# A change to a kernel

A Trainium2 kernel in Tile for eight cores. Each change is traced through the code before it is run; then its result is given, and at the end why.

## The inputs

From the reference program:

~~~python
D_MODEL = 2048
BATCH = 1
SEQ = 512
DEPTH = 1
N_META = 16
CHUNK = 64
N_HEADS_A = 8
HEAD_DIM_K = 128
HEAD_DIM_V = 128
QK_DIM = N_HEADS_A * HEAD_DIM_K
V_DIM = N_HEADS_A * HEAD_DIM_V
CONV_K = 4
POOL_WINDOWS = (2, 4, 8, 16)
N_POOL_GROUPS = 4
POOL_GROUP_DIM = 256
POOL_DIM = N_POOL_GROUPS * POOL_GROUP_DIM
FFN_DIM = -(-(8 * D_MODEL) // (3 * 256)) * 256
RMS_EPS = 1e-6
L2_EPS = 1e-6
IN_SIZES = (QK_DIM, QK_DIM, V_DIM, V_DIM, N_HEADS_A, N_HEADS_A, POOL_DIM, D_MODEL, D_MODEL)
IN_DIM = QK_DIM * 2 + V_DIM * 2 + N_HEADS_A * 2 + POOL_DIM + D_MODEL * 2
kernel_name = 'hybrid_gated_deltanet_multiscale_pool_block'
_drawn_inputs = setup_float32
def setup_float32(seed: int = 0) -> dict:
    key = jax.random.key(0)
    ks = jax.random.split(key, 20)
    f32 = jnp.float32
    nrm = lambda k, shape, scale: jax.random.normal(k, shape, f32) * scale
    gain = lambda k, shape: 1.0 + 0.02 * jax.random.normal(k, shape, f32)
    dt_init = jnp.exp(jax.random.uniform(ks[5], (DEPTH, N_HEADS_A), f32, np.log(1e-3), np.log(1e-1)))
    return {
        'x': nrm(ks[0], (BATCH, SEQ, D_MODEL), 1.0),
        'meta_tokens': nrm(ks[1], (N_META, D_MODEL), 1.0),
        'norm_mix_w': gain(ks[2], (DEPTH, D_MODEL)),
        'w_in': nrm(ks[3], (DEPTH, D_MODEL, IN_DIM), D_MODEL ** -0.5),
        'conv_w': nrm(ks[4], (DEPTH, CONV_K, 2 * QK_DIM + V_DIM), CONV_K ** -0.5),
        'a_log': jnp.log(jax.random.uniform(ks[6], (DEPTH, N_HEADS_A), f32, 1.0, 16.0)),
        'dt_bias': dt_init + jnp.log(-jnp.expm1(-dt_init)),
        'o_norm_w': gain(ks[7], (DEPTH, HEAD_DIM_V)),
        'w_proj_a': nrm(ks[8], (DEPTH, V_DIM, D_MODEL), V_DIM ** -0.5),
        'pool_w': nrm(ks[9], (DEPTH, N_POOL_GROUPS, POOL_GROUP_DIM, POOL_GROUP_DIM), POOL_GROUP_DIM ** -0.5),
        'pool_scale': gain(ks[10], (DEPTH, POOL_DIM)),
        'w_proj_b': nrm(ks[11], (DEPTH, POOL_DIM, D_MODEL), POOL_DIM ** -0.5),
        'w_out': nrm(ks[12], (DEPTH, D_MODEL, D_MODEL), D_MODEL ** -0.5),
        'norm_ffn_w': gain(ks[13], (DEPTH, D_MODEL)),
        'w_ffn_gate': nrm(ks[14], (DEPTH, D_MODEL, FFN_DIM), D_MODEL ** -0.5),
        'w_ffn_up': nrm(ks[15], (DEPTH, D_MODEL, FFN_DIM), D_MODEL ** -0.5),
        'w_ffn_down': nrm(ks[16], (DEPTH, FFN_DIM, D_MODEL), FFN_DIM ** -0.5),
        'norm_final_w': gain(ks[17], (D_MODEL,)),
    }
def setup_float32(seed=0):
    import zlib
    import numpy as np
    out = dict(_drawn_inputs(seed))
    spreads = {}
    factors = {'norm_mix_w': 3.821,
     'o_norm_w': 27.66,
     'pool_scale': 22.708,
     'norm_ffn_w': 14.935,
     'norm_final_w': 7.997}
    for name, (base, spread) in spreads.items():
        noise = np.random.default_rng([zlib.crc32(name.encode()), seed]).standard_normal(out[name].shape)
        drawn = base * np.exp(spread * noise) if base else spread * noise
        out[name] = __import__('jax').numpy.asarray(drawn.astype(out[name].dtype))
    for name, factor in factors.items():
        out[name] = (out[name] * factor).astype(out[name].dtype)
    return out
def setup_inputs():
    return {k: jnp.asarray(v).astype(jnp.bfloat16) for k, v in setup_float32(0).items()}
~~~

## The kernel

This version passes the check below. Parts that the changes do not touch are left out, as marked.

~~~python
import numpy as np
import ml_dtypes
import concourse.bass as bass
from concourse import mybir
BF = mybir.dt.bfloat16
F32 = mybir.dt.float32
OP = mybir.AluOpType
AF = mybir.ActivationFunctionType
ET = mybir.EngineType
GROUPS = [list(range(8))]
C3 = ("core_a", "core_b", "hbm")
def input_shard_spec():
    return {
        "x": (None, C3, None),
        "a_log": (None, C3),
        "dt_bias": (None, C3),
        "w_proj_a": (None, None, C3),
        "w_proj_b": (None, None, C3),
        "w_out": (None, None, C3),
        "pool_w": (None, ("core_a", "core_b"), None, "hbm"),
        "pool_scale": (None, C3),
        "norm_ffn_w": (None, C3),
        "norm_final_w": (C3,),
        "w_ffn_gate": (None, None, C3),
        "w_ffn_up": (None, None, C3),
        "w_ffn_down": (None, None, C3),
    }
def _consts():
    bf = ml_dtypes.bfloat16
    i = np.arange(128)[:, None]
    j = np.arange(128)[None, :]
    ident = (i == j).astype(np.float32)
    masks = []
    for l in range(7):
        b = 1 << l
        masks.append(((i // (2 * b) == j // (2 * b)) & ((i // b) % 2 == 1) & ((j // b) % 2 == 0)).astype(np.float32))
    up = (i <= j).astype(np.float32)
    mt = np.where(i <= j, 0.0, -1e30).astype(np.float32)
    ms = np.where(j < i, 0.0, 1e30).astype(np.float32)
    cb = np.stack([ident, np.ones((128, 128), np.float32)] + masks + [mt, ms], axis=1).astype(bf)
    cf = np.stack([up, mt, ms, ident, np.ones((128, 128), np.float32)], axis=1).astype(np.float32)
    pw = np.zeros((4, 128, 3, 128), np.float32)
    s = np.arange(128)[:, None]
    t = np.arange(128)[None, :]
    for g in range(4):
        win = 2 << g
        pw[g, :, 0] = ((s <= t) & (t - s < win)) / win - (s == t)
        pw[g, :, 1] = ((t + 128 - s) < win) / win
        sm = np.arange(16)[:, None]
        pw[g, :16, 2] = ((t + 16 - sm) < win) / win
    return cb, cf, pw.astype(bf)
def _spec():
    t = {}
    def a(name, shape, dt, b, d):
        t[name] = (shape, dt, b, d)
    a("cb", [11, 128], BF, 0, 9)
    a("cf", [5, 128], F32, 0, 8)
    a("epst", [4], F32, 0, 9)
    a("xm", [2048], BF, 0, 3)
    a("sq", [2048], BF, 0, 1)
    a("ss", [4], F32, 0, 1)
    a("wn", [16], BF, 0, 1)
    a("warm", [512], BF, 0, 1)
    a("wnr", [128], BF, 0, 0)
    a("of32", [128], F32, 0, 1)
    a("diagf", [64], F32, 0, 1)
    a("rsb", [64], F32, 0, 1)
    a("rbx", [8, 64], F32, 0, 5)
    a("rt", [4], F32, 0, 3)
    a("rtj", [128], F32, 0, 3)
    a("zr", [512], BF, 4, 4)
    a("diag", [16], BF, 0, 1)
    a("hm", [16, 16], BF, 0, 4)
    for j in range(4):
        a(f"hx{j}", [4, 64], BF, 0, 1)
        a(f"hn{j}", [8, 4, 64], BF, 0, 5)
        a(f"hc{j}", [4, 8, 64], BF, 1, 2)
    a("xg", [8, 256], BF, 0, 4)
    a("w_k", [16, 128], BF, 0, 2)
    a("w_q", [16, 128], BF, 0, 2)
    a("w_v", [16, 128], BF, 0, 4)
    a("w_vp", [16, 144], BF, 0, 2)
    a("cw", [3, 4], BF, 0, 4)
    a("dg", [12, 128], BF, 1, 4)
    a("w_z", [16, 128], BF, 1, 4)
    a("w_g0", [16, 256], BF, 0, 1)
    a("w_g1", [16, 256], BF, 2, 5)
# ... lines 88 to 108 left out
    a("vm", [128], BF, 2, 5)
    a("pS", [4, 128], BF, 1, 3)
    a("pm", [128], BF, 1, 3)
    a("ab", [5, 2], F32, 0, 3)
    a("sk", [528], BF, 2, 3)
    a("sqq", [512], BF, 2, 5)
    for n in ("af",):
        a(n, [2], F32, 1, 3)
    a("nega", [1], F32, 1, 3)
    for n in ("t1", "t2", "gg", "beta", "gc", "gl", "eg", "ekd", "egl", "beg", "nke", "r2", "br2", "rr"):
        a(n, [5], F32, 1, 5)
    a("gB", [5, 128], F32, 1, 2)
    a("dT", [4, 128], F32, 2, 2)
    a("dS", [4, 128], F32, 2, 2)
    a("gbs", [4, 128], F32, 2, 2)
# ... lines 124 to 161 left out
    for h in range(2):
# ... lines 163 to 177 left out
        a(f"sst{h}", [2], F32, 7, 8)
        a(f"st{h}", [8, 2], F32, 6, 8)
        a(f"rs{h}", [2], F32, 8, 8)
        a(f"dgr{h}", [2, 128], F32, 8, 8)
        a(f"rbc{h}", [256], F32, 8, 8)
        a(f"tail{h}", [8, 256], BF, 6, 9)
        a(f"tt{h}", [4, 256], BF, 8, 9)
        for i in range(5):
            a(f"act{h}{i}", [8, 256], BF, 6, 9)
    for i in range(3):
        a(f"gs{i}", [256], F32, 8, 8)
        a(f"sg{i}", [256], BF, 8, 8)
        a(f"us{i}", [256], BF, 8, 8)
        a(f"ac{i}", [256], BF, 8, 8)
    for n in range(4):
        a(f"fs{n}", [258], BF, 9, 9)
# ... lines 194 to 199 left out
def _pack(spec):
    size = {n: -(-int(np.prod(s)) * (4 if dt == F32 else 2) // 32) * 32 for n, (s, dt, b, d) in spec.items()}
    off = {}
    for n in sorted(spec, key=lambda n: (-size[n], spec[n][2])):
# ... lines 204 to 210 left out
        off[n] = p
    return off, size, max(off[n] + size[n] for n in off)
def kernel(tc, ins, outs):
    nc = tc.nc
    out = outs[0]
    cb_np, cf_np, pw_np = _consts()
    cb_d = nc.inline_tensor(cb_np, name="cbconst")
    cf_d = nc.inline_tensor(cf_np, name="cfconst")
    pw_d = nc.inline_tensor(pw_np, name="pwconst")
    V, S, P, G, SY = nc.vector, nc.scalar, nc.tensor, nc.gpsimd, nc.sync
    SYNC = mybir.DependencyInfo(mybir.DependencyClass.Sync, mybir.DependencyReason.DATA)
# ... lines 222 to 228 left out
    ):
        tiles = {}
        def T(name, parts=128):
            if name not in tiles:
                shape, dt, b, d = spec[name]
                tiles[name] = pool.tile([parts] + shape, dt, offset=offs_[name], name="t_" + name)
            return tiles[name]
        def ps(shape, tag, dt=F32):
            nb = {"a": 3, "b": 2, "c": 2, "d": 1}[tag]
            return psum.tile(shape, dt, tag=tag, bufs=nb, name="ps" + tag)
        def mm(o, l, r, st, sp):
            return P.matmul(o, lhsT=l, rhs=r, start=st, stop=sp)
        def after(inst, dep):
            tc.add_manual_dep(inst.ins, dep.ins.name, SYNC, reason="queue order")
            return inst
        xm = T("xm", 80)
        cb, cf, wn = T("cb"), T("cf"), T("wn")
        ident, ones = cb[:, 0, :], cb[:, 1, :]
        sq, ss, hm, xg = T("sq", 80), T("ss", 80), T("hm"), T("xg", 64)
        diag, diagf, rsb, rbx, of32 = T("diag", 80), T("diagf", 64), T("rsb"), T("rbx"), T("of32", 64)
        hx = [T(f"hx{j}") for j in range(4)]
        hn = [T(f"hn{j}") for j in range(4)]
        SY.dma_start(out=xm[0:64], in_=ins["x"][0])
        cc1 = tc.collective(replica_groups=GROUPS, shared_outs=[t[:] for t in hn] + [xg[:], rbx[:]], sems=6, stream="hn")
        cc = cc1.__enter__()
        wnr = T("wnr", 16)
        S.dma_start(out=cb[:, 0:2], in_=cb_d[:, 0:2, :])
        S.dma_start(out=wnr[:], in_=ins["norm_mix_w"][0].rearrange("(k p) -> k p", p=128))
        S.preload_act_table_set("natural_log_exp_and_others")
        warm = T("warm")
        V.memset(warm[:], 0.0)
        def warmup(n):
            pwm = ps([128, 512], "b")
            for _ in range(n):
                mm(pwm[:], warm[:, 0:128], warm[:], True, True)
        pid = SY.partition_id()
        vpid = V.partition_id()
        win = ins["w_in"][0].rearrange("(k p) n -> p k n", p=128)
        def wload(dst, col, n, ks=slice(0, 16)):
            return SY.dma_start(out=dst, in_=win[:, ks, bass.ds(pid * n + col, n)])
        w_g = [T("w_g0"), T("w_g1")]
        wload(w_g[0][:, 0:8], 5136 + 2048, 256, slice(0, 8))
        SY.dma_start(out=xm[64:80], in_=ins["meta_tokens"][:, :])
        epst = T("epst")
        for i, v in enumerate([1e-6, 1.28e-10, 1.0]):
            G.memset(epst[:, i:i + 1], v)
        G.memset(of32[:], 1.0)
        e6, eq, e1 = epst[:, 0:1], epst[:, 1:2], epst[:, 2:3]
        gpid = G.partition_id()
        pre = {}
        for nm in "kqv":
            pre[nm] = T("pre" + nm)
            G.memset(pre[nm][:, 0:3], 0.0)
        ab = T("ab")
        G.memset(ab[:], 0.0)
        warmup(6)
        pwn = ps([128, 16], "d", BF)
        P.transpose(pwn[:], wnr[:], cb[0:16, 0, 0:16])
        V.tensor_copy(wn[:], pwn[:])
        S.activation(sq[0:64], xm[0:64], AF.Square, accum_out=ss[0:64, 0:1])
        S.activation(ss[0:64, 1:2], ss[0:64, 0:1], AF.Ln, scale=1.0 / 2048, bias=e6[0:64])
        S.activation(ss[0:64, 1:2], ss[0:64, 1:2], AF.Exp, scale=-0.5)
        hx_i = []
        for j in range(4):
            pt = ps([128, 4, 64], "a", BF)
            for k in range(4):
                P.transpose(pt[:, k], xm[0:64, (4 * j + k) * 128:(4 * j + k + 1) * 128], cb[0:64, 0, 0:64])
            wv = wn[:, 4 * j:4 * j + 4].unsqueeze(2)
            hx_i.append(V.tensor_tensor(hx[j][:], pt[:], wv.to_broadcast([128, 4, 64]), op=OP.mult))
            cc.remote_dma_broadcast_einops(
                hn[j][:].rearrange("p r k t -> p r (k t)"), hx[j][:].rearrange("p k t -> p (k t)"),
                remote_sem=cc.sems[j], repeat="R p f -> S p R f")
        warmup(3)
        V.tensor_scalar(diagf[:], cb[0:64, 0, 0:64], ss[0:64, 1:2], None, op0=OP.mult)
        prs = ps([128, 64], "c")
        mm(prs[:], of32[:], diagf[:], True, True)
        V.tensor_copy(rsb[:], prs[:])
        cc.remote_dma_broadcast_einops(rbx[:], rsb[:], remote_sem=cc.sems[5], repeat="R p f -> S p R f")
        warmup(2)
        cc.remote_dma_broadcast_einops(xg[:], xm[0:64, :], remote_sem=cc.sems[4], rearrange="R p (S c) -> S p R c")
        cc.wait_inc(cc.sems[4], 16, acquire=[xg[:]])
        for j in range(4):
            cc.wait_inc(cc.sems[j], 16, acquire=[hn[j][:]])
        cc.wait_inc(cc.sems[5], 16, acquire=[rbx[:]])
        rb = rbx[:].rearrange("p r t -> p (r t)")
        cc1.__exit__(None, None, None)
        S.activation(sq[64:80], xm[64:80], AF.Square, accum_out=ss[64:80, 0:1])
        S.activation(ss[64:80, 1:2], ss[64:80, 0:1], AF.Ln, scale=1.0 / 2048, bias=e6[64:80])
        S.activation(ss[64:80, 1:2], ss[64:80, 1:2], AF.Exp, scale=-0.5)
        V.tensor_scalar(diag[64:80], cb[64:80, 0, 64:80], ss[64:80, 1:2], None, op0=OP.mult)
        def hnk(kt):
            return hn[kt // 4][:, :, kt % 4, :]
        w_k, w_q, w_v, w_vp, w_z = T("w_k"), T("w_q"), T("w_v"), T("w_vp"), T("w_z")
        adt, pwc, cw = T("adt"), T("pwc"), T("cw")
        after(wload(w_g[0][:, 8:16], 5136 + 2048, 256, slice(8, 16)), hx_i[1])
        for s in range(3):
            i = SY.dma_start(
                out=cw[:, s], in_=ins["conv_w"][0][:, bass.ds(pid * 128 + s * 1024, 128)].rearrange("j c -> c j"))
            if s == 0:
                after(i, hx_i[3])
        SY.dma_start(out=w_vp[:, :, 128:144], in_=win[:, :, 4096:4112])
        wload(w_vp[:, :, 0:128], 4112, 128)
        SY.dma_start(out=cf[:, 0:1], in_=cf_d[:, 0:1, :])
        SY.dma_start(out=adt[:, 0:1], in_=ins["a_log"][0:1, :].partition_broadcast(128).rearrange("p a b -> p (a b)"))
        SY.dma_start(out=adt[:, 1:2], in_=ins["dt_bias"][0:1, :].partition_broadcast(128).rearrange("p a b -> p (a b)"))
        wload(w_k[:], 1024, 128)
        SY.dma_start(out=cb[:, 2:11], in_=cb_d[:, 2:11, :])
        SY.dma_start(out=pwc[:], in_=pw_d[bass.ds(pid // 2, 1)].rearrange("o p a b -> (o p) a b"))
        wload(w_q[:], 0, 128)
        wload(w_v[:], 2048, 128)
        hc = [T(f"hc{j}") for j in range(4)]
        tg = T("tg")
        dg = T("dg")
        def mkdg(s):
            for j in range(4):
                V.tensor_scalar(dg[:, s * 4 + j], ident, cw[:, s, j:j + 1], None, op0=OP.mult)
        pga = [ps([128, 512], "a"), ps([128, 512], "a")]
        for j in range(4):
            for i in range(2):
                for kt in range(4 * j, 4 * j + 4):
                    mm(pga[i][:], w_g[0][:, kt, 128 * i:128 * i + 128], hnk(kt), kt == 0, kt == 15)
            V.tensor_copy(hc[j][:], hn[j][:].rearrange("p r k t -> p k r t"))
            if j == 2:
                for s in (1, 0, 2):
                    mkdg(s)
        for i in range(2):
            V.tensor_tensor(tg[:, i], pga[i][:], rb, op=OP.mult)
        pmt = ps([128, 16, 16], "d")
        for kt in range(16):
            mm(pmt[:, kt], xm[64:80, kt * 128:kt * 128 + 128], diag[64:80], True, True)
        V.tensor_tensor(hm[:], pmt[:], wn[:].unsqueeze(2).to_broadcast([128, 16, 16]), op=OP.mult)
        rt, rtj = T("rt"), T("rtj")
        pS, pm = T("pS"), T("pm", 16)
        pps = [ps([128, 2, 144], "b"), ps([128, 2, 144], "b")]
        for c in range(4):
            for kt in range(16):
                stt = hc[kt // 4][:, kt % 4, 2 * c:2 * c + 2].rearrange("p r t -> p (r t)")
                mm(pps[c // 2][:, c % 2], stt, w_vp[:, kt], kt == 0, kt == 15)
            if c == 1:
                for i in range(4):
                    V.scalar_tensor_tensor(rtj[:], rb[:, 128 * i:128 * i + 128], 1.0, ident, op0=OP.mult, op1=OP.mult,
                                           accum_out=rt[:, i:i + 1])
            if c % 2:
                for i in (c - 1, c):
                    V.tensor_scalar(ab[:, i], pps[c // 2][:, i % 2, bass.ds(vpid + 128, 2, step=8)], rt[:, i:i + 1], None, op0=OP.mult)
        ppm = ps([16, 144], "d")
        for kt in range(16):
            mm(ppm[:], hm[:, kt], w_vp[:, kt], kt == 0, kt == 15)
        V.tensor_copy(ab[0:16, 4], ppm[:, bass.ds(vpid + 128, 2, step=8)])
        V.tensor_copy(pm[:], ppm[:, 0:128])
        af, nega = T("af"), T("nega")
        V.tensor_copy(af[:], adt[:])
        S.activation(nega[:], af[:, 0:1], AF.Exp)
        t1, t2, gg, beta = T("t1"), T("t2"), T("gg"), T("beta")
        V.tensor_scalar(t1[:], ab[:, :, 1], af[:, 1:2], None, op0=OP.add)
        S.activation(t2[:], t1[:], AF.Abs)
        S.activation(t2[:], t2[:], AF.Exp, scale=-1.0)
        S.activation(t2[:], t2[:], AF.Ln, bias=1.0)
        V.scalar_tensor_tensor(t1[:], t1[:], 0.0, t2[:], op0=OP.max, op1=OP.add)
        V.tensor_scalar(gg[:], t1[:], nega[:], -1.0, op0=OP.mult, op1=OP.mult)
        S.activation(beta[:], ab[:, :, 0], AF.Exp, scale=-1.0)
        for i in range(4):
            S.activation(pS[:, i], pps[i // 2][:, i % 2, 0:128], AF.Copy, scale=rt[:, i:i + 1])
        gB = T("gB")
        V.tensor_copy(gB[:], gg[:].unsqueeze(2).to_broadcast([128, 5, 128]))
        V.tensor_scalar(beta[:], beta[:], 1.0, None, op0=OP.add)
        V.reciprocal(beta[:], beta[:])
        pmeta = ps([128, 5, 16], "d")
        def part(p, w, j):
            for kt in range(4 * j, 4 * j + 4):
                r = mm(p[:], w[:, kt], hnk(kt), kt == 0, kt == 15)
            return r
        def meta(i, w):
            for kt in range(16):
                mm(pmeta[:, i], w[:, kt], hm[:, kt], kt == 0, kt == 15)
        pk = ps([128, 512], "a")
        for j in range(3):
            part(pk, w_k, j)
        pgc = ps([128, 512], "c")
        mm(pgc[:, 0:5], cf[:, 0], gg[:], True, True)
        mm(pgc[:, 128:144], gB[0:16, 4], cf[0:16, 0, 0:16], True, True)
        pgb = ps([128, 4, 128], "c")
        for c in range(4):
            mm(pgb[:, c], gB[:, c], cf[:, 0], True, True)
        gc, gl = T("gc"), T("gl")
        V.tensor_copy(gc[:], pgc[:, 0:5])
        V.tensor_copy(gl[:, 0:4], pgb[:, :, 127])
        V.tensor_copy(gl[:, 4:5], pgc[:, 143:144])
        gbs = T("gbs")
        S.copy(gbs[:], pgb[:])
        dT, dS, dSm = T("dT"), T("dS"), T("dSm", 16)
        V.scalar_tensor_tensor(dSm[:], pgc[0:16, 128:144], gc[0:16, 4:5], cb[0:16, 10, 0:16], op0=OP.subtract, op1=OP.add)
        for c in range(4):
            V.scalar_tensor_tensor(dS[:, c], pgb[:, c], gc[:, c:c + 1], cb[:, 10], op0=OP.subtract, op1=OP.add)
        G.tensor_tensor(dT[:], gbs[:], gc[:, 0:4].unsqueeze(2).to_broadcast([128, 4, 128]), op=OP.subtract)
        G.tensor_tensor(dT[:], dT[:], cb[:, 9:10].to_broadcast([128, 4, 128]), op=OP.add)
# ... lines 425 to 452 left out
        cc = cc2.__enter__()
        cc.remote_dma_broadcast_einops(pall[:], pooled[:], remote_sem=cc.sems[0], repeat="R p f -> S p R f")
        cc.wait_inc(cc.sems[0], 16, acquire=[pall[:]])
        after(wload(w_z[:], 3072, 128), k_last)
        pq = ps([128, 512], "a")
# ... lines 458 to 476 left out
        after(wload(w_g[1][:], 5136, 256), q_last)
        after(SY.dma_start(out=poolw[:], in_=ins["pool_w"][0, 0].rearrange("(k p) n -> p k n", p=128)), q_last)
        SY.dma_start(out=pscale[:], in_=ins["pool_scale"][0].rearrange("(p o) -> p o", o=1))
        SY.dma_start(out=onw[:], in_=ins["o_norm_w"][0].rearrange("(p o) -> p o", o=1))
        SY.dma_start(out=nfw[:], in_=ins["norm_ffn_w"][0].rearrange("(k p) -> p k", p=128))
        SY.dma_start(out=wfin[:], in_=ins["norm_final_w"][:].partition_broadcast(128))
        w_a, w_b, w_o = T("w_a"), T("w_b"), T("w_o")
        SY.dma_start(out=w_b[:], in_=ins["w_proj_b"][0].rearrange("(k p) n -> p k n", p=128))
        SY.dma_start(out=w_a[:], in_=ins["w_proj_a"][0].rearrange("(k p) n -> p k n", p=128))
        SY.dma_start(out=w_o[:], in_=ins["w_out"][0].rearrange("(k p) n -> p k n", p=128))
        SY.dma_start(out=cf[:, 3:5], in_=cf_d[:, 3:5, :])
        A, Am = T("A"), T("Am", 16)
        kx = [kT[:, 16 + 128 * c:144 + 128 * c] for c in range(4)]
        pgr = ps([128, 4, 128], "b")
        for c in range(4):
            mm(pgr[:, c], kx[c], kx[c], True, True)
        pgrm = ps([128, 512], "c")
        mm(pgrm[0:16, 0:16], kT[:, 0:16], kT[:, 0:16], True, True)
        for c in range(4):
            mm(pgrm[:, 16 + c:17 + c], sk[:, 16 + 128 * c:144 + 128 * c], ones[:, 0:1], True, True)
        mm(pgrm[0:16, 20:21], sk[:, 0:16], ones[:, 0:1], True, True)
        nke, r2, br2, rr = T("nke"), T("r2"), T("br2"), T("rr")
# ... lines 499 to 510 left out
        def offmask(l, eng):
            t = T(f"off{l % 4}")
            eng.tensor_tensor(t[:], A[:], cb[:, 2 + l:3 + l, :].to_broadcast([128, 4, 128]), op=OP.mult)
            return t
        def offmask_m(l):
            t = T(f"offm{l}", 16)
            G.tensor_tensor(t[:], Am[:].unsqueeze(1), cb[0:16, 2 + l:3 + l, 0:16], op=OP.mult)
            return t
# ... lines 519 to 533 left out
        raw = []
        def fill(n):
            for _ in range(n):
                if queue:
                    queue.pop(0)()
        def add(f, *a):
            queue.append(lambda: f(*a))
        hold = {}
        def evac_q():
            V.tensor_tensor(pre["q"][:, 19:531], pq[:], rb, op=OP.mult)
            V.tensor_copy(pre["q"][:, 3:19], pmeta[:, 1])
        def conv_q(j):
            if j == 0:
                hold["cq"] = ps([128, 512], "a")
            mm(hold["cq"][:], dg[:, j], pre["q"][:, 16 + j:528 + j], j == 0, j == 3)
            if j == 3:
                S.activation(qT[:], hold["cq"][:], AF.Silu)
                S.activation(sqq[:], qT[:], AF.Square, scale=0.128)
                V.tensor_tensor(qd[:], qT[:], egb[:], op=OP.mult)
        def unit_v(kt):
            if kt == 0:
                hold["v"] = ps([128, 512], "a")
            mm(hold["v"][:], w_v[:, kt], hnk(kt), kt == 0, kt == 15)
            if kt == 15:
                meta(2, w_v)
                V.tensor_tensor(pre["v"][:, 19:531], hold["v"][:], rb, op=OP.mult)
                V.tensor_copy(pre["v"][:, 3:19], pmeta[:, 2])
        def conv_v(c):
            if c == 0:
                hold["cv"] = ps([128, 4, 128], "a")
            for j in range(4):
                mm(hold["cv"][:, c], pre["v"][:, 16 + 128 * c + j:144 + 128 * c + j], dg[:, 8 + j], j == 0, j == 3)
            if c == 3:
                S.activation(vt[:], hold["cv"][:], AF.Silu)
                V.tensor_tensor(vb[:], vt[:], rr[:, 0:4].unsqueeze(2).to_broadcast([128, 4, 128]), op=OP.mult)
        def unit_vm():
            pvm = ps([128, 512], "a")
            for j in range(4):
                mm(pvm[0:16, 0:128], pre["v"][:, j:16 + j], dg[:, 8 + j], j == 0, j == 3)
            S.activation(vm[:], pvm[0:16, 0:128], AF.Silu)
            V.tensor_scalar(vbm[:], vm[:], rr[0:16, 4:5], None, op0=OP.mult)
        def unit_zb():
            V.tensor_copy(psf[:], pscale[:])
            V.tensor_copy(nff[:], nfw[:])
            pzb = ps([128, 512], "a")
            for k in range(2):
                mm(pzb[:], poolw[:, k], pair[:, k], k == 0, k == 1)
            V.tensor_scalar(zb[:], pzb[:], psf[:], None, op0=OP.mult)
            cc.remote_dma_broadcast_einops(zball[:], zb[:], remote_sem=cc.sems[1], repeat="R p f -> S p R f")
            cc.wait_inc(cc.sems[1], 16, acquire=[zball[:]])
        def unit_z(kt):
            if kt == 0:
                hold["z"] = ps([128, 512], "a")
            mm(hold["z"][:], w_z[:, kt], hnk(kt), kt == 0, kt == 15)
            if kt == 15:
                assert table[0] == "silu"
                V.tensor_tensor(zr[:], hold["z"][:], rb, op=OP.mult)
                S.activation(zs[:], zr[:], AF.Silu)
                V.tensor_scalar(zw[:], zs[:], onw[:], None, op0=OP.mult)
        def unit_g(i, kt):
            if kt == 0:
                hold["g"] = ps([128, 512], "a")
            mm(hold["g"][:], w_g[1][:, kt, 128 * i:128 * i + 128], hnk(kt), kt == 0, kt == 15)
            if kt == 15:
                V.tensor_tensor(tg[:, 2 + i], hold["g"][:], rb, op=OP.mult)
                if table[0] == "silu":
                    S.activation(tg[:, 2 + i], tg[:, 2 + i], AF.Tanh, scale=0.5)
                else:
                    raw.append(2 + i)
        ybp = {}
        def unit_y(h, ct, r):
            if ct == 0 and r == 0:
                ybp[h] = ps([128, 2, 256], "a")
            mm(ybp[h][:, ct], w_b[:, r, 128 * ct:128 * ct + 128], zball[:, r, 256 * h:256 * h + 256], r == 0, r == 7)
            if ct == 1 and r == 7:
                V.scalar_tensor_tensor(m2[h][:], tg[:, 0:2, 256 * h:256 * h + 256], 1.0, ybp[h][:], op0=OP.add, op1=OP.mult)
        xT = T("xT")
        def unit_xt():
            ptx = ps([128, 2, 512], "a", BF)
            for r in range(8):
                for ct in range(2):
                    P.transpose(ptx[:, ct, 64 * r:64 * r + 64], xg[:, r, 128 * ct:128 * ct + 128], cb[0:64, 0, 0:64])
            S.copy(xT[:], ptx[:])
        for kt in range(16):
# ... lines 618 to 622 left out
        for kt in range(16):
# ... lines 624 to 637 left out
        def ibc(n, p):
            return cb[0:p, 0:1, 0:p].to_broadcast([p, n, p])
        def xstep(l, o, RT, n, p, tag, nm):
            px = ps([p, n, p], tag)
            for c in range(n):
                mm(px[:, c], o[c], cb[0:p, 0, 0:p] if l == 0 else RT[:, 0, c], True, True)
            X = T(f"X{nm}{l % 2}", p) if l else None
            if l:
                if p == 16:
                    V.tensor_copy(X[:], px[:])
                else:
                    S.copy(X[:], px[:])
            return px, X
# ... lines 651 to 664 left out
        RT = [None, None]
# ... lines 666 to 713 left out
        for hf in range(2):
# ... lines 715 to 747 left out
        for hf in range(2):
            cc.wait_inc(cc.sems[2 + hf], 16, acquire=[oall[hf][:]])
        cc2.__exit__(None, None, None)
        S.preload_act_table_set("silu_and_others")
# ... lines 752 to 756 left out
        tail = [T(f"tail{h}", 64) for h in range(2)]
        cc3 = tc.collective(replica_groups=GROUPS, shared_outs=[t[:] for h in range(2) for t in mall[h]], sems=4,
                            stream="mrg")
        cc = cc3.__enter__()
        for hf in range(2):
# ... lines 762 to 778 left out
        for hf in range(2):
            for ct in range(2):
                cc.wait_inc(cc.sems[2 * hf + ct], 16, acquire=[mall[hf][ct][:]])
        cc3.__exit__(None, None, None)
        gsrc = ins["w_ffn_gate"][0].rearrange("(k p) n -> p k n", p=128)
# ... lines 784 to 786 left out
        def paced(inst, lag=2):
            if len(chain) >= lag:
                after(inst, chain[-lag])
            chain.append(inst)
# ... lines 791 to 801 left out
        cc = cc4.__enter__()
        def sumsq(hf):
            hs = T(f"hs{hf}")
            pst = ps([128, 2], "d")
            for t in range(2):
                for ct in range(2):
                    mm(pst[:, t:t + 1], hs[:, ct, 128 * t:128 * t + 128], cb[:, 1, 0:1], ct == 0, ct == 1)
            sst = T(f"sst{hf}")
            V.tensor_copy(sst[:], pst[:])
            cc.remote_dma_broadcast_einops(st[hf][:], sst[:], remote_sem=cc.sems[4 + hf], repeat="R p f -> S p R f")
            G.tensor_copy(h2b[hf][:], T(f"h2{hf}")[:])
        for hf in range(2):
# ... lines 814 to 829 left out
        for hf in range(2):
            for ct in range(2):
                cc.wait_inc(cc.sems[2 * hf + ct], 16, acquire=[hall[hf][ct][:]])
        cc.wait_inc(cc.sems[4], 16, acquire=[st[0][:]])
        rbc = [T(f"rbc{h}") for h in range(2)]
        t2t = [T(f"tt{h}") for h in range(2)]
        def rstd(hf):
            rs, dgr = T(f"rs{hf}"), T(f"dgr{hf}")
            V.tensor_reduce(rs[:], st[hf][:].rearrange("p r t -> p t r"), axis=mybir.AxisListType.X, op=OP.add)
            S.activation(rs[:], rs[:], AF.Ln, scale=1.0 / 2048, bias=e6)
            S.activation(rs[:], rs[:], AF.Exp, scale=-0.5)
            for t in range(2):
                V.tensor_scalar(dgr[:, t], cf[:, 3], rs[:, t:t + 1], None, op0=OP.mult)
        def rstd2(hf):
            dgr = T(f"dgr{hf}")
            prb = ps([128, 2, 128], "d")
            for t in range(2):
                mm(prb[:, t], cf[:, 4], dgr[:, t], True, True)
            V.tensor_copy(rbc[hf][:], prb[:].rearrange("p a b -> p (a b)"))
        def wdload(dep):
            dsrc = ins["w_ffn_down"][0]
            for r in range(8):
                i = SY.dma_start(out=w_d[:, r], in_=dsrc[r * 704:r * 704 + 640, :].rearrange("(i p) n -> p i n", p=128))
                if r == 0:
                    after(i, dep)
            dtl = dsrc.rearrange("(r x) n -> x r n", x=704)
            SY.dma_start(out=w_dt[0:64], in_=dtl[640:704, 0::2, :])
            SY.dma_start(out=w_dt[64:128], in_=dtl[640:704, 1::2, :])
        korder = [2 * r + c for c in range(2) for r in range(8)]
        def gu(dst, hf, c0):
            for n, k in enumerate(korder):
                i = mm(dst, w_gu[k // 4][:, k % 4, c0:c0 + 128], hall[hf][k % 2][:, k // 2], n == 0, n == 15)
            return i
        cnt = [0]
        def temps():
            i = cnt[0] % 3
            cnt[0] += 1
            return [T(f"{n}{i}") for n in ("gs", "sg", "us", "ac")]
        rstd(0)
        for hf in range(2):
            ptl = ps([128, 256], "a")
            tl_last = gu(ptl[:], hf, 640)
            if hf == 0:
                wdload(tl_last)
                sumsq(1)
                cc.wait_inc(cc.sems[5], 16, acquire=[st[1][:]])
                rstd2(0)
                rstd(1)
                S.preload_act_table_set("silu_and_others")
            gs, sg, us, ac = temps()
            V.tensor_tensor(gs[0:64], ptl[0:64], rbc[hf][0:64], op=OP.mult)
            S.activation(sg[0:64], gs[0:64], AF.Silu)
            V.tensor_tensor(us[0:64], ptl[64:128], rbc[hf][64:128], op=OP.mult)
            V.tensor_tensor(ac[0:64], us[0:64], sg[0:64], op=OP.mult)
            s0 = 6 + 6 * hf
            cc.remote_dma_broadcast_einops(tail[hf][:], ac[0:64, :], remote_sem=cc.sems[s0], repeat="R p f -> S p R f")
            for i in range(5):
                pg = ps([128, 2, 256], "a")
                gu(pg[:, 0], hf, 128 * i)
                gu(pg[:, 1], hf, 768 + 128 * i)
                if hf == 0 and i == 3:
                    rstd2(1)
                if i == 2:
                    cc.wait_inc(cc.sems[s0], 16, acquire=[tail[hf][:]])
                    V.tensor_copy(t2t[hf][0:64], tail[hf][:, 0::2])
                    V.tensor_copy(t2t[hf][64:128], tail[hf][:, 1::2])
                gs, sg, us, ac = temps()
                V.tensor_tensor(gs[:], pg[:, 0], rbc[hf][:], op=OP.mult)
                S.activation(sg[:], gs[:], AF.Silu)
                V.tensor_tensor(us[:], pg[:, 1], rbc[hf][:], op=OP.mult)
                V.tensor_tensor(ac[:], us[:], sg[:], op=OP.mult)
                cc.remote_dma_broadcast_einops(act[hf][i][:], ac[:], remote_sem=cc.sems[s0 + 1 + i],
                                               repeat="R p f -> S p R f")
        for hf in range(2):
            s0 = 6 + 6 * hf
            for i in range(5):
                cc.wait_inc(cc.sems[s0 + 1 + i], 16, acquire=[act[hf][i][:]])
        cc4.__exit__(None, None, None)
        S.preload_act_table_set("natural_log_exp_and_others")
        fal = [T(f"fal{i}") for i in range(4)]
        cc5 = tc.collective(replica_groups=GROUPS, shared_outs=[t[:] for t in fal], sems=4, stream="fin")
        cc = cc5.__enter__()
        def final(n):
            rf = T(f"rf{n}")
            V.tensor_reduce(rf[:], fal[n][:, :, 256:258].bitcast(F32).rearrange("p r t -> p t r"),
                            axis=mybir.AxisListType.X, op=OP.add)
            S.activation(rf[:], rf[:], AF.Ln, scale=1.0 / 2048, bias=e6)
            S.activation(rf[:], rf[:], AF.Exp, scale=-0.5)
            ot = T(f"ot{n % 2}")
            V.tensor_scalar(ot[:], fal[n][:, :, 0:256], rf[:], None, op0=OP.mult)
            SY.dma_start(out=out[0, 128 * n:128 * n + 128, :], in_=ot[:].rearrange("p r c -> p (r c)"))
        for hf in range(2):
            for t in range(2):
# ... lines 923 to 935 left out
                cc.remote_dma_broadcast_einops(fal[n][:].bitcast(F32), fs[:].bitcast(F32), remote_sem=cc.sems[n],
                                               repeat="R p f -> S p R f")
                cc.wait_inc(cc.sems[n], 16, acquire=[fal[n][:]])
                if n >= 1:
                    final(n - 1)
# ... lines 941 to 943 left out
~~~

## The check

Each version is built for the chip and then run in the instruction-level simulator with its race detector on. The run must end, and the outputs must be finite and agree with the reference within bounds. A version can fail by a data race, a semaphore race, a deadlock, NaN or inf, wrong values, a read of memory that it has not written, or a refusal by the build. The simulator fills memory that was never written with NaN and refuses most reads of bytes that still belong to an earlier tile. Tile gives a tile its slot at its first write; tiles of one tag take their slots in the order in which the code first writes them, while other ready work may be reordered; a deadlock over slots is found when the kernel is built.

## Change 1, to the kernel above

~~~diff
--- before.py
+++ after.py
@@ -8,6 +8,8 @@
 AF = mybir.ActivationFunctionType
 ET = mybir.EngineType
 GROUPS = [list(range(8))]
+KS = (2, 4, 4, 4, 2)
+KT = [(j, k) for j, n in enumerate(KS) for k in range(n)]
 C3 = ("core_a", "core_b", "hbm")
 def input_shard_spec():
     return {
@@ -37,8 +39,7 @@
     up = (i <= j).astype(np.float32)
     mt = np.where(i <= j, 0.0, -1e30).astype(np.float32)
     ms = np.where(j < i, 0.0, 1e30).astype(np.float32)
-    cb = np.stack([ident, np.ones((128, 128), np.float32)] + masks + [mt, ms], axis=1).astype(bf)
-    cf = np.stack([up, mt, ms, ident, np.ones((128, 128), np.float32)], axis=1).astype(np.float32)
+    cb = np.stack([ident, np.ones((128, 128), np.float32)] + masks + [mt, ms, up], axis=1).astype(bf)
     pw = np.zeros((4, 128, 3, 128), np.float32)
     s = np.arange(128)[:, None]
     t = np.arange(128)[None, :]
@@ -48,13 +49,12 @@
         pw[g, :, 1] = ((t + 128 - s) < win) / win
         sm = np.arange(16)[:, None]
         pw[g, :16, 2] = ((t + 16 - sm) < win) / win
-    return cb, cf, pw.astype(bf)
+    return cb, pw.astype(bf)
 def _spec():
     t = {}
     def a(name, shape, dt, b, d):
         t[name] = (shape, dt, b, d)
-    a("cb", [11, 128], BF, 0, 9)
-    a("cf", [5, 128], F32, 0, 8)
+    a("cb", [12, 128], BF, 0, 9)
     a("epst", [4], F32, 0, 9)
     a("xm", [2048], BF, 0, 3)
     a("sq", [2048], BF, 0, 1)
@@ -71,10 +71,11 @@
     a("zr", [512], BF, 4, 4)
     a("diag", [16], BF, 0, 1)
     a("hm", [16, 16], BF, 0, 4)
-    for j in range(4):
-        a(f"hx{j}", [4, 64], BF, 0, 1)
-        a(f"hn{j}", [8, 4, 64], BF, 0, 5)
-        a(f"hc{j}", [4, 8, 64], BF, 1, 2)
+    for j, n in enumerate(KS):
+        a(f"hx{j}", [n, 64], BF, 0, 1)
+        a(f"hn{j}", [8, n, 64], BF, 0, 5)
+        a(f"hc{j}", [n, 8, 64], BF, 1, 2)
+    a("id64", [64], BF, 0, 1)
     a("xg", [8, 256], BF, 0, 4)
     a("w_k", [16, 128], BF, 0, 2)
     a("w_q", [16, 128], BF, 0, 2)
@@ -117,7 +118,9 @@
     a("nega", [1], F32, 1, 3)
     for n in ("t1", "t2", "gg", "beta", "gc", "gl", "eg", "ekd", "egl", "beg", "nke", "r2", "br2", "rr"):
         a(n, [5], F32, 1, 5)
-    a("gB", [5, 128], F32, 1, 2)
+    a("gB", [2, 5, 128], BF, 1, 2)
+    a("gh", [2, 5], BF, 1, 2)
+    a("gf", [5], F32, 1, 2)
     a("dT", [4, 128], F32, 2, 2)
     a("dS", [4, 128], F32, 2, 2)
     a("gbs", [4, 128], F32, 2, 2)
@@ -178,7 +181,10 @@
         a(f"sst{h}", [2], F32, 7, 8)
         a(f"st{h}", [8, 2], F32, 6, 8)
         a(f"rs{h}", [2], F32, 8, 8)
-        a(f"dgr{h}", [2, 128], F32, 8, 8)
+        a(f"dgr{h}", [2, 2, 128], BF, 8, 8)
+        a(f"rsh{h}", [2], BF, 8, 8)
+        a(f"rsf{h}", [2], F32, 8, 8)
+        a(f"rsl{h}", [2], F32, 8, 8)
         a(f"rbc{h}", [256], F32, 8, 8)
         a(f"tail{h}", [8, 256], BF, 6, 9)
         a(f"tt{h}", [4, 256], BF, 8, 9)
@@ -213,9 +219,8 @@
 def kernel(tc, ins, outs):
     nc = tc.nc
     out = outs[0]
-    cb_np, cf_np, pw_np = _consts()
+    cb_np, pw_np = _consts()
     cb_d = nc.inline_tensor(cb_np, name="cbconst")
-    cf_d = nc.inline_tensor(cf_np, name="cfconst")
     pw_d = nc.inline_tensor(pw_np, name="pwconst")
     V, S, P, G, SY = nc.vector, nc.scalar, nc.tensor, nc.gpsimd, nc.sync
     SYNC = mybir.DependencyInfo(mybir.DependencyClass.Sync, mybir.DependencyReason.DATA)
@@ -242,18 +247,25 @@
             tc.add_manual_dep(inst.ins, dep.ins.name, SYNC, reason="queue order")
             return inst
         xm = T("xm", 80)
-        cb, cf, wn = T("cb"), T("cf"), T("wn")
+        cb, wn = T("cb"), T("wn")
         ident, ones = cb[:, 0, :], cb[:, 1, :]
         sq, ss, hm, xg = T("sq", 80), T("ss", 80), T("hm"), T("xg", 64)
         diag, diagf, rsb, rbx, of32 = T("diag", 80), T("diagf", 64), T("rsb"), T("rbx"), T("of32", 64)
-        hx = [T(f"hx{j}") for j in range(4)]
-        hn = [T(f"hn{j}") for j in range(4)]
+        hx = [T(f"hx{j}") for j in range(len(KS))]
+        hn = [T(f"hn{j}") for j in range(len(KS))]
         SY.dma_start(out=xm[0:64], in_=ins["x"][0])
-        cc1 = tc.collective(replica_groups=GROUPS, shared_outs=[t[:] for t in hn] + [xg[:], rbx[:]], sems=6, stream="hn")
+        cc1 = tc.collective(replica_groups=GROUPS, shared_outs=[t[:] for t in hn] + [xg[:], rbx[:]], sems=7, stream="hn")
         cc = cc1.__enter__()
         wnr = T("wnr", 16)
+        win = ins["w_in"][0].rearrange("(k p) n -> p k n", p=128)
+        w_vp = T("w_vp")
+        S.dma_start(out=wnr[:], in_=ins["norm_mix_w"][0].rearrange("(k p) -> k p", p=128))
         S.dma_start(out=cb[:, 0:2], in_=cb_d[:, 0:2, :])
-        S.dma_start(out=wnr[:], in_=ins["norm_mix_w"][0].rearrange("(k p) -> k p", p=128))
+        S.dma_start(out=w_vp[:, :, 128:144], in_=win[:, :, 4096:4112])
+        id64 = T("id64", 64)
+        G.memset(id64[:], 1.0)
+        G.affine_select(out=id64[:], in_=id64[:], pattern=[[-1, 64]], compare_op=OP.is_equal, fill=0.0, base=0,
+                        channel_multiplier=1)
         S.preload_act_table_set("natural_log_exp_and_others")
         warm = T("warm")
         V.memset(warm[:], 0.0)
@@ -263,12 +275,10 @@
                 mm(pwm[:], warm[:, 0:128], warm[:], True, True)
         pid = SY.partition_id()
         vpid = V.partition_id()
-        win = ins["w_in"][0].rearrange("(k p) n -> p k n", p=128)
         def wload(dst, col, n, ks=slice(0, 16)):
             return SY.dma_start(out=dst, in_=win[:, ks, bass.ds(pid * n + col, n)])
         w_g = [T("w_g0"), T("w_g1")]
         wload(w_g[0][:, 0:8], 5136 + 2048, 256, slice(0, 8))
-        SY.dma_start(out=xm[64:80], in_=ins["meta_tokens"][:, :])
         epst = T("epst")
         for i, v in enumerate([1e-6, 1.28e-10, 1.0]):
             G.memset(epst[:, i:i + 1], v)
@@ -281,96 +291,98 @@
             G.memset(pre[nm][:, 0:3], 0.0)
         ab = T("ab")
         G.memset(ab[:], 0.0)
-        warmup(6)
+        warmup(5)
         pwn = ps([128, 16], "d", BF)
-        P.transpose(pwn[:], wnr[:], cb[0:16, 0, 0:16])
+        P.transpose(pwn[:], wnr[:], id64[0:16, 0:16])
         V.tensor_copy(wn[:], pwn[:])
         S.activation(sq[0:64], xm[0:64], AF.Square, accum_out=ss[0:64, 0:1])
         S.activation(ss[0:64, 1:2], ss[0:64, 0:1], AF.Ln, scale=1.0 / 2048, bias=e6[0:64])
         S.activation(ss[0:64, 1:2], ss[0:64, 1:2], AF.Exp, scale=-0.5)
         hx_i = []
-        for j in range(4):
-            pt = ps([128, 4, 64], "a", BF)
-            for k in range(4):
-                P.transpose(pt[:, k], xm[0:64, (4 * j + k) * 128:(4 * j + k + 1) * 128], cb[0:64, 0, 0:64])
-            wv = wn[:, 4 * j:4 * j + 4].unsqueeze(2)
-            hx_i.append(V.tensor_tensor(hx[j][:], pt[:], wv.to_broadcast([128, 4, 64]), op=OP.mult))
+        k0 = 0
+        for j, n in enumerate(KS):
+            pt = ps([128, n, 64], "a" if j < 3 else "c", BF)
+            for k in range(n):
+                P.transpose(pt[:, k], xm[0:64, (k0 + k) * 128:(k0 + k + 1) * 128], id64[:])
+            wv = wn[:, k0:k0 + n].unsqueeze(2)
+            hx_i.append(V.tensor_tensor(hx[j][:], pt[:], wv.to_broadcast([128, n, 64]), op=OP.mult))
             cc.remote_dma_broadcast_einops(
                 hn[j][:].rearrange("p r k t -> p r (k t)"), hx[j][:].rearrange("p k t -> p (k t)"),
                 remote_sem=cc.sems[j], repeat="R p f -> S p R f")
+            k0 += n
         warmup(3)
-        V.tensor_scalar(diagf[:], cb[0:64, 0, 0:64], ss[0:64, 1:2], None, op0=OP.mult)
-        prs = ps([128, 64], "c")
+        V.tensor_scalar(diagf[:], id64[:], ss[0:64, 1:2], None, op0=OP.mult)
+        prs = ps([128, 64], "d")
         mm(prs[:], of32[:], diagf[:], True, True)
         V.tensor_copy(rsb[:], prs[:])
-        cc.remote_dma_broadcast_einops(rbx[:], rsb[:], remote_sem=cc.sems[5], repeat="R p f -> S p R f")
+        cc.remote_dma_broadcast_einops(rbx[:], rsb[:], remote_sem=cc.sems[6], repeat="R p f -> S p R f")
         warmup(2)
-        cc.remote_dma_broadcast_einops(xg[:], xm[0:64, :], remote_sem=cc.sems[4], rearrange="R p (S c) -> S p R c")
-        cc.wait_inc(cc.sems[4], 16, acquire=[xg[:]])
-        for j in range(4):
+        cc.remote_dma_broadcast_einops(xg[:], xm[0:64, :], remote_sem=cc.sems[5], rearrange="R p (S c) -> S p R c")
+        cc.wait_inc(cc.sems[5], 16, acquire=[xg[:]])
+        for j in range(len(KS)):
             cc.wait_inc(cc.sems[j], 16, acquire=[hn[j][:]])
-        cc.wait_inc(cc.sems[5], 16, acquire=[rbx[:]])
+        cc.wait_inc(cc.sems[6], 16, acquire=[rbx[:]])
         rb = rbx[:].rearrange("p r t -> p (r t)")
         cc1.__exit__(None, None, None)
-        S.activation(sq[64:80], xm[64:80], AF.Square, accum_out=ss[64:80, 0:1])
-        S.activation(ss[64:80, 1:2], ss[64:80, 0:1], AF.Ln, scale=1.0 / 2048, bias=e6[64:80])
-        S.activation(ss[64:80, 1:2], ss[64:80, 1:2], AF.Exp, scale=-0.5)
-        V.tensor_scalar(diag[64:80], cb[64:80, 0, 64:80], ss[64:80, 1:2], None, op0=OP.mult)
         def hnk(kt):
-            return hn[kt // 4][:, :, kt % 4, :]
-        w_k, w_q, w_v, w_vp, w_z = T("w_k"), T("w_q"), T("w_v"), T("w_vp"), T("w_z")
+            j, k = KT[kt]
+            return hn[j][:, :, k, :]
+        w_k, w_q, w_v, w_z = T("w_k"), T("w_q"), T("w_v"), T("w_z")
         adt, pwc, cw = T("adt"), T("pwc"), T("cw")
         after(wload(w_g[0][:, 8:16], 5136 + 2048, 256, slice(8, 16)), hx_i[1])
-        for s in range(3):
-            i = SY.dma_start(
-                out=cw[:, s], in_=ins["conv_w"][0][:, bass.ds(pid * 128 + s * 1024, 128)].rearrange("j c -> c j"))
-            if s == 0:
-                after(i, hx_i[3])
-        SY.dma_start(out=w_vp[:, :, 128:144], in_=win[:, :, 4096:4112])
-        wload(w_vp[:, :, 0:128], 4112, 128)
-        SY.dma_start(out=cf[:, 0:1], in_=cf_d[:, 0:1, :])
+        after(SY.dma_start(out=xm[64:80], in_=ins["meta_tokens"][:, :]), hx_i[-1])
+        wload(w_vp[:, 0:8, 0:128], 4112, 128, slice(0, 8))
+        wload(w_vp[:, 8:16, 0:128], 4112, 128, slice(8, 16))
         SY.dma_start(out=adt[:, 0:1], in_=ins["a_log"][0:1, :].partition_broadcast(128).rearrange("p a b -> p (a b)"))
         SY.dma_start(out=adt[:, 1:2], in_=ins["dt_bias"][0:1, :].partition_broadcast(128).rearrange("p a b -> p (a b)"))
         wload(w_k[:], 1024, 128)
-        SY.dma_start(out=cb[:, 2:11], in_=cb_d[:, 2:11, :])
+        SY.dma_start(out=cb[:, 2:12], in_=cb_d[:, 2:12, :])
+        for s in range(3):
+            SY.dma_start(
+                out=cw[:, s], in_=ins["conv_w"][0][:, bass.ds(pid * 128 + s * 1024, 128)].rearrange("j c -> c j"))
         SY.dma_start(out=pwc[:], in_=pw_d[bass.ds(pid // 2, 1)].rearrange("o p a b -> (o p) a b"))
         wload(w_q[:], 0, 128)
         wload(w_v[:], 2048, 128)
-        hc = [T(f"hc{j}") for j in range(4)]
+        hc = [T(f"hc{j}") for j in range(len(KS))]
         tg = T("tg")
         dg = T("dg")
         def mkdg(s):
             for j in range(4):
                 V.tensor_scalar(dg[:, s * 4 + j], ident, cw[:, s, j:j + 1], None, op0=OP.mult)
+        S.activation(sq[64:80], xm[64:80], AF.Square, accum_out=ss[64:80, 0:1])
+        S.activation(ss[64:80, 1:2], ss[64:80, 0:1], AF.Ln, scale=1.0 / 2048, bias=e6[64:80])
+        S.activation(ss[64:80, 1:2], ss[64:80, 1:2], AF.Exp, scale=-0.5)
         pga = [ps([128, 512], "a"), ps([128, 512], "a")]
-        for j in range(4):
-            for i in range(2):
-                for kt in range(4 * j, 4 * j + 4):
-                    mm(pga[i][:], w_g[0][:, kt, 128 * i:128 * i + 128], hnk(kt), kt == 0, kt == 15)
+        kt = 0
+        for j, n in enumerate(KS):
+            for k in range(kt, kt + n):
+                for i in range(2):
+                    mm(pga[i][:], w_g[0][:, k, 128 * i:128 * i + 128], hnk(k), k == 0, k == 15)
+            kt += n
             V.tensor_copy(hc[j][:], hn[j][:].rearrange("p r k t -> p k r t"))
-            if j == 2:
-                for s in (1, 0, 2):
-                    mkdg(s)
+        rt, rtj = T("rt"), T("rtj")
+        pS, pm = T("pS"), T("pm", 16)
+        pps = [ps([128, 144], t) for t in "bbcc"]
+        def ptok(c, kt):
+            j, k = KT[kt]
+            mm(pps[c][:], hc[j][:, k, 2 * c:2 * c + 2].rearrange("p r t -> p (r t)"), w_vp[:, kt], kt == 0, kt == 15)
+        V.tensor_scalar(diag[64:80], cb[64:80, 0, 64:80], ss[64:80, 1:2], None, op0=OP.mult)
+        for c in range(4):
+            for kt in range(8):
+                ptok(c, kt)
         for i in range(2):
             V.tensor_tensor(tg[:, i], pga[i][:], rb, op=OP.mult)
+        for i in range(4):
+            V.scalar_tensor_tensor(rtj[:], rb[:, 128 * i:128 * i + 128], 1.0, ident, op0=OP.mult, op1=OP.mult,
+                                   accum_out=rt[:, i:i + 1])
         pmt = ps([128, 16, 16], "d")
         for kt in range(16):
             mm(pmt[:, kt], xm[64:80, kt * 128:kt * 128 + 128], diag[64:80], True, True)
         V.tensor_tensor(hm[:], pmt[:], wn[:].unsqueeze(2).to_broadcast([128, 16, 16]), op=OP.mult)
-        rt, rtj = T("rt"), T("rtj")
-        pS, pm = T("pS"), T("pm", 16)
-        pps = [ps([128, 2, 144], "b"), ps([128, 2, 144], "b")]
         for c in range(4):
-            for kt in range(16):
-                stt = hc[kt // 4][:, kt % 4, 2 * c:2 * c + 2].rearrange("p r t -> p (r t)")
-                mm(pps[c // 2][:, c % 2], stt, w_vp[:, kt], kt == 0, kt == 15)
-            if c == 1:
-                for i in range(4):
-                    V.scalar_tensor_tensor(rtj[:], rb[:, 128 * i:128 * i + 128], 1.0, ident, op0=OP.mult, op1=OP.mult,
-                                           accum_out=rt[:, i:i + 1])
-            if c % 2:
-                for i in (c - 1, c):
-                    V.tensor_scalar(ab[:, i], pps[c // 2][:, i % 2, bass.ds(vpid + 128, 2, step=8)], rt[:, i:i + 1], None, op0=OP.mult)
+            for kt in range(8, 16):
+                ptok(c, kt)
+            V.tensor_scalar(ab[:, c], pps[c][:, bass.ds(vpid + 128, 2, step=8)], rt[:, c:c + 1], None, op0=OP.mult)
         ppm = ps([16, 144], "d")
         for kt in range(16):
             mm(ppm[:], hm[:, kt], w_vp[:, kt], kt == 0, kt == 15)
@@ -388,9 +400,14 @@
         V.tensor_scalar(gg[:], t1[:], nega[:], -1.0, op0=OP.mult, op1=OP.mult)
         S.activation(beta[:], ab[:, :, 0], AF.Exp, scale=-1.0)
         for i in range(4):
-            S.activation(pS[:, i], pps[i // 2][:, i % 2, 0:128], AF.Copy, scale=rt[:, i:i + 1])
-        gB = T("gB")
-        V.tensor_copy(gB[:], gg[:].unsqueeze(2).to_broadcast([128, 5, 128]))
+            S.activation(pS[:, i], pps[i][:, 0:128], AF.Copy, scale=rt[:, i:i + 1])
+        gB, gh, gf = T("gB"), T("gh"), T("gf")
+        V.tensor_copy(gh[:, 0], gg[:])
+        V.tensor_copy(gf[:], gh[:, 0])
+        V.tensor_tensor(gh[:, 1], gg[:], gf[:], op=OP.subtract)
+        V.tensor_copy(gB[:], gh[:].unsqueeze(3).to_broadcast([128, 2, 5, 128]))
+        for s in (1, 0, 2):
+            mkdg(s)
         V.tensor_scalar(beta[:], beta[:], 1.0, None, op0=OP.add)
         V.reciprocal(beta[:], beta[:])
         pmeta = ps([128, 5, 16], "d")
@@ -405,11 +422,15 @@
         for j in range(3):
             part(pk, w_k, j)
         pgc = ps([128, 512], "c")
-        mm(pgc[:, 0:5], cf[:, 0], gg[:], True, True)
-        mm(pgc[:, 128:144], gB[0:16, 4], cf[0:16, 0, 0:16], True, True)
+        up = cb[:, 11]
+        for i in range(2):
+            mm(pgc[:, 0:5], up, gh[:, i], i == 0, i == 1)
+        for i in range(2):
+            mm(pgc[:, 128:144], gB[0:16, i, 4], up[0:16, 0:16], i == 0, i == 1)
         pgb = ps([128, 4, 128], "c")
         for c in range(4):
-            mm(pgb[:, c], gB[:, c], cf[:, 0], True, True)
+            for i in range(2):
+                mm(pgb[:, c], gB[:, i, c], up, i == 0, i == 1)
         gc, gl = T("gc"), T("gl")
         V.tensor_copy(gc[:], pgc[:, 0:5])
         V.tensor_copy(gl[:, 0:4], pgb[:, :, 127])
@@ -484,7 +505,6 @@
         SY.dma_start(out=w_b[:], in_=ins["w_proj_b"][0].rearrange("(k p) n -> p k n", p=128))
         SY.dma_start(out=w_a[:], in_=ins["w_proj_a"][0].rearrange("(k p) n -> p k n", p=128))
         SY.dma_start(out=w_o[:], in_=ins["w_out"][0].rearrange("(k p) n -> p k n", p=128))
-        SY.dma_start(out=cf[:, 3:5], in_=cf_d[:, 3:5, :])
         A, Am = T("A"), T("Am", 16)
         kx = [kT[:, 16 + 128 * c:144 + 128 * c] for c in range(4)]
         pgr = ps([128, 4, 128], "b")
@@ -838,13 +858,18 @@
             V.tensor_reduce(rs[:], st[hf][:].rearrange("p r t -> p t r"), axis=mybir.AxisListType.X, op=OP.add)
             S.activation(rs[:], rs[:], AF.Ln, scale=1.0 / 2048, bias=e6)
             S.activation(rs[:], rs[:], AF.Exp, scale=-0.5)
+            rsh, rsf, rsl = T(f"rsh{hf}"), T(f"rsf{hf}"), T(f"rsl{hf}")
+            V.tensor_copy(rsh[:], rs[:])
+            V.tensor_copy(rsf[:], rsh[:])
+            V.tensor_tensor(rsl[:], rs[:], rsf[:], op=OP.subtract)
             for t in range(2):
-                V.tensor_scalar(dgr[:, t], cf[:, 3], rs[:, t:t + 1], None, op0=OP.mult)
+                V.tensor_scalar(dgr[:, 0, t], ident, rsf[:, t:t + 1], None, op0=OP.mult)
+                V.tensor_scalar(dgr[:, 1, t], ident, rsl[:, t:t + 1], None, op0=OP.mult)
         def rstd2(hf):
             dgr = T(f"dgr{hf}")
             prb = ps([128, 2, 128], "d")
-            for t in range(2):
-                mm(prb[:, t], cf[:, 4], dgr[:, t], True, True)
+            for i in range(2):
+                mm(prb[:].rearrange("p a b -> p (a b)"), ones, dgr[:, i].rearrange("p a b -> p (a b)"), i == 0, i == 1)
             V.tensor_copy(rbc[hf][:], prb[:].rearrange("p a b -> p (a b)"))
         def wdload(dep):
             dsrc = ins["w_ffn_down"][0]
@@ -873,19 +898,22 @@
                 wdload(tl_last)
                 sumsq(1)
                 cc.wait_inc(cc.sems[5], 16, acquire=[st[1][:]])
-                rstd2(0)
-                rstd(1)
-                S.preload_act_table_set("silu_and_others")
-            gs, sg, us, ac = temps()
-            V.tensor_tensor(gs[0:64], ptl[0:64], rbc[hf][0:64], op=OP.mult)
-            S.activation(sg[0:64], gs[0:64], AF.Silu)
-            V.tensor_tensor(us[0:64], ptl[64:128], rbc[hf][64:128], op=OP.mult)
-            V.tensor_tensor(ac[0:64], us[0:64], sg[0:64], op=OP.mult)
             s0 = 6 + 6 * hf
-            cc.remote_dma_broadcast_einops(tail[hf][:], ac[0:64, :], remote_sem=cc.sems[s0], repeat="R p f -> S p R f")
             for i in range(5):
                 pg = ps([128, 2, 256], "a")
                 gu(pg[:, 0], hf, 128 * i)
+                if i == 0:
+                    if hf == 0:
+                        rstd2(0)
+                        rstd(1)
+                        S.preload_act_table_set("silu_and_others")
+                    gs, sg, us, ac = temps()
+                    V.tensor_tensor(gs[0:64], ptl[0:64], rbc[hf][0:64], op=OP.mult)
+                    S.activation(sg[0:64], gs[0:64], AF.Silu)
+                    V.tensor_tensor(us[0:64], ptl[64:128], rbc[hf][64:128], op=OP.mult)
+                    V.tensor_tensor(ac[0:64], us[0:64], sg[0:64], op=OP.mult)
+                    cc.remote_dma_broadcast_einops(tail[hf][:], ac[0:64, :], remote_sem=cc.sems[s0],
+                                                   repeat="R p f -> S p R f")
                 gu(pg[:, 1], hf, 768 + 128 * i)
                 if hf == 0 and i == 3:
                     rstd2(1)
~~~

### Trace

1. Hunks in order.
   - `KS`/`KT` split 16 K-tiles as 2,4,4,4,2.
   - `_consts` drops `cf` and adds `up` as `cb` row 11.
   - `_spec`: `cb` is [12,128]; `hx/hn/hc` have five members; new `id64`, `gh`, `gf`, `rsh/rsf/rsl`; `gB` and `dgr` become bf16 pairs.
   - `cc1` gets `sems=7`; the gate columns of `w_vp` load on the ACT queue; `id64` is built on GpSimd.
   - The meta rows of `xm` load later. `pt` uses tags a,a,a,c,c; `prs` uses d.
   - `w_vp` loads in two halves; `cw` and `mkdg` move later.
   - `pga` runs K-tile-outer; `pps` becomes four tiles b,b,c,c filled in two halves.
   - The decay sums and `rstd`/`rstd2` use hi/lo bf16 matmuls.
   - The FFN tail's elementwise work moves inside `i == 0`.

2. Does the split cover every K-tile once? `k0` goes 0,2,6,10,14,16. `KT[0]=(0,0)`, `KT[2]=(1,0)`, `KT[7]=(2,1)`, `KT[15]=(4,1)`. The `pga` counter `kt` visits the same bounds, so `start` falls at k=0 and `stop` at k=15. `hx{j}` is [n,64], `wn[:, k0:k0+n]` is [128,n], and `hn{j}` is [8,n,64]. `hnk` returns [128,8,64], 512 columns. Consistent.

3. Semaphores: `hn[0..4]` use `cc.sems[0..4]`, `xg` uses 5, `rbx` uses 6. Each sender names the index that its `wait_inc` names, and seven exist. No index is shared by two transfers, so one transfer's increments cannot meet another's wait.

4. `id64`: `G.memset(id64[:], 1.0)` fills 64 partitions. `affine_select` evaluates p − i and keeps the 1.0 where it equals zero, filling 0.0 elsewhere, which is the identity. Could the second Pool instruction read stale bytes of another Q7 core? Each partition reads only itself, so the Trainium skill's warning on consecutive Pool instructions does not bite. Readers are `P.transpose(pwn[:], wnr[:], id64[0:16, 0:16])`, the `pt` transposes and `diagf`, all written after it in the code and tracked on the tile. SBUF only, so legal for GpSimd.

5. PSUM at the head. Tags give 3+2+2+1 = 8 banks. `pt` j=0,1,2 take the three a slots; j=3,4 take both c slots, each freed by its `hx` multiply. `prs` in d follows `pwn`, freed by `V.tensor_copy(wn[:], pwn[:])`. Warmup tiles in b have no readers. The next first writes in a are `pga[0]`, `pga[1]`, `pk`: three slots.

6. `pps`: first writes come with `ptok(0,0)` in b, `ptok(1,0)` in b, `ptok(2,0)` and `ptok(3,0)` in c. Could the second halves be cut off from the first by a clear? Each c has its own bank; `start` is true only at kt=0, and the intervening `pmt` writes d. So kt=8..15 accumulate on kt=0..7. `pmt` waits for `rsb`'s copy out of `prs`; `ppm` follows the `hm` read.

7. Is there a slot cycle at `pgc`, which needs c? It waits for readers of `pps[2]`: the `ab` scaling and `S.activation(pS[:, i], pps[i][:, 0:128], ...)`. Those need `rt` (written before the second half) and no later matmul. `pgb` likewise waits on `pps[3]`. No cycle.

8. The `ab` read: `bass.ds(vpid + 128, 2, step=8)` reaches columns 135 and 143 at vpid 7, inside 144. `rt[:, c:c+1]` is written by the four `accum_out` operations before the loop.

9. `w_vp` bytes: columns 128:144 come from the ACT queue, columns 0:128 from two SY loads over kt 0:8 and 8:16. `ptok(c, 0)` reads all 144 columns; all three writers precede it. Their destinations are disjoint.

10. Meta rows: `after(SY.dma_start(out=xm[64:80], ...), hx_i[-1])` holds SY until the last `hx` multiply, which needs x, `wnr`, `id64` and PE, none fed by later SY loads. The `Square` on `xm[64:80]` now stands after the DMA, and `diag` after the exponential. `hm` precedes `ppm` and `meta`.

11. `mkdg` runs after `gB`; `cw` is loaded earlier on SY. The first use of `dg` is among left-out lines or later units; the printed `conv_q`, `conv_v` and `unit_vm` come later.

12. Decay sums: `gh[:,0]` is bf16(gg), `gf` its exact fp32, `gh[:,1]` the residual. `gh[:].unsqueeze(3)` broadcasts to [128,2,5,128], 2560 bytes as before. `up` is 0/1, exact in bf16, so about 16 significant bits remain: small against the bf16 tolerances around it. Row 11 arrives through `cb[:, 2:12]`, with `mt`, `ms` still 9 and 10.

13. Bank sharing in `pgc`: columns 0:5 finish both passes before the first pass on 128:144 sets `start`. The Trainium skill's PSUM page says that flag clears the bits over the bank, not data; the finished sums stay. In `pgb` each c closes its pair before the next begins. Good.

14. `rstd`: `rsf` and `rsl` are fp32 per-partition scalars against `ident`; `dgr[:,0]` is exact and `dgr[:,1]` the rounded residual. `rstd2` contracts `ones` with [128,256], i=0 starting and i=1 stopping one group, 1 KiB in a bank. Output order (t, token) matches `rbc`.

15. FFN reordering: is `rbc[0]` read before it is written? At hf=0, i=0, `rstd2(0)` precedes the `gs` multiply. `rbc[1]` comes from `rstd2(1)` at hf=0, i=3. The wait on `cc.sems[5]` still precedes `rstd(1)`. `temps()` is still called tail first, so rotation is unchanged. `pg[:,1]` starts after `pg[:,0]` stopped; `ptl` holds another a slot. `tail`'s wait at i=2 follows its send at i=0.

16. Does anything still need `cf`? All printed uses are replaced. Only rows 0, 3 and 4 were ever loaded; left-out lines cannot be checked for them.

17. Lifetimes: `diag`, `ss`, `wn` and `id64` end at 1, and their last readers come before the first phase-2 writes such as `dS`. `cf` frees 2560 bytes and the additions are under 1 KiB, so space shrinks. `_pack` is partly left out.

18. Forecast: no fault follows from the printed lines. The riskiest new access is the four-bank `pps` accumulation split around `pmt`, closed by `pps = [ps([128, 144], t) for t in "bbcc"]` with `pmt` in d. A pass is expected.

Verdict before the run: it passes the check (chance of passing: 84 in 100).

### Result

The version passed the check.

## Why change 1 passed

A near version read memory that it had not written, or went out of bounds:

~~~text
concourse.bass_interp.WorkerFailure: Worker process crashed during simulation: 1 (exit code 1), 2 (exit code 1), 3 (exit code 1), 4 (exit code 1), 5 (exit code 1), 6 (exit code 1), 7 (exit code 1), 8 (exit code 1)
Worker 1 raised RuntimeError: Attempt to read data for sbuf tensor t_xm_102 (id: 6) accessed memory that's uninitialized
(The other workers' errors are in this exception's `raised`, and on stderr.)
~~~

From that version to this one (the hunks that bear on the fault; one other is left out):

~~~diff
--- before.py
+++ after.py
@@ -325,8 +325,4 @@
         rb = rbx[:].rearrange("p r t -> p (r t)")
         cc1.__exit__(None, None, None)
-        S.activation(sq[64:80], xm[64:80], AF.Square, accum_out=ss[64:80, 0:1])
-        S.activation(ss[64:80, 1:2], ss[64:80, 0:1], AF.Ln, scale=1.0 / 2048, bias=e6[64:80])
-        S.activation(ss[64:80, 1:2], ss[64:80, 1:2], AF.Exp, scale=-0.5)
-        V.tensor_scalar(diag[64:80], cb[64:80, 0, 64:80], ss[64:80, 1:2], None, op0=OP.mult)
         def hnk(kt):
             j, k = KT[kt]
@@ -335,7 +331,7 @@
         adt, pwc, cw = T("adt"), T("pwc"), T("cw")
         after(wload(w_g[0][:, 8:16], 5136 + 2048, 256, slice(8, 16)), hx_i[1])
-        after(wload(w_vp[:, 0:8, 0:128], 4112, 128, slice(0, 8)), hx_i[-1])
+        after(SY.dma_start(out=xm[64:80], in_=ins["meta_tokens"][:, :]), hx_i[-1])
+        wload(w_vp[:, 0:8, 0:128], 4112, 128, slice(0, 8))
         wload(w_vp[:, 8:16, 0:128], 4112, 128, slice(8, 16))
-        SY.dma_start(out=xm[64:80], in_=ins["meta_tokens"][:, :])
         SY.dma_start(out=adt[:, 0:1], in_=ins["a_log"][0:1, :].partition_broadcast(128).rearrange("p a b -> p (a b)"))
         SY.dma_start(out=adt[:, 1:2], in_=ins["dt_bias"][0:1, :].partition_broadcast(128).rearrange("p a b -> p (a b)"))
@@ -354,4 +350,7 @@
             for j in range(4):
                 V.tensor_scalar(dg[:, s * 4 + j], ident, cw[:, s, j:j + 1], None, op0=OP.mult)
+        S.activation(sq[64:80], xm[64:80], AF.Square, accum_out=ss[64:80, 0:1])
+        S.activation(ss[64:80, 1:2], ss[64:80, 0:1], AF.Ln, scale=1.0 / 2048, bias=e6[64:80])
+        S.activation(ss[64:80, 1:2], ss[64:80, 1:2], AF.Exp, scale=-0.5)
         pga = [ps([128, 512], "a"), ps([128, 512], "a")]
         kt = 0
~~~

The fragile place is the meta rows of `xm`. This change takes their load out of its early position, before `epst`, and issues it after `cc1` closes: `after(SY.dma_start(out=xm[64:80], in_=ins["meta_tokens"][:, :]), hx_i[-1])`. Before it, the only write to `xm` is `xm[0:64]`.

What keeps it right is that `S.activation(sq[64:80], xm[64:80], AF.Square, ...)` stands below that DMA in the code. Tile therefore records a read after write, and the activation waits for the data. `diag` follows the `Exp` that fills `ss[64:80, 1:2]`, and the `pmt` matmuls, which also read `xm[64:80]`, come later still.

In the near version the `Square` stood right after `cc1.__exit__(None, None, None)`, above the DMA. Tile orders accesses in the order the code traces them, so the later DMA could only be a write after that read. The message names `t_xm` and uninitialized memory, not the instruction. By the code's order the reader is this `Square`: it is the only printed read of rows 64 to 80 traced before the load, and the `xg` send reads `xm[0:64, :]` only.

The deciding rule comes from the code's order, Tile's dependency tracking and the checker's ban on unwritten reads. What the near version would give on a chip is not run.

The trace in hindsight. Step 10 decided it: "The `Square` on `xm[64:80]` now stands after the DMA" is the order that the near version lacked. Step 18 named the split `pps` accumulation as the riskiest access, while the near run failed at `xm`; step 10 had already covered that place.

Recounted: `KS` sums to 16, `gB` stays 2560 bytes, `cf` frees 2560, and the additions come to 640.

Steps 11, 16 and 17 rested partly on left-out lines (first use of `dg`, other uses of `cf`, `_pack`). The pass settles these for build and simulator.

To carry over. When a change delays the load of part of a tile, find every read of those rows and check that each stands after the new load in code order, because Tile does not move a later write ahead of an earlier read.
